# A change to a kernel

A Trainium2 kernel in raw Bass. Each change is traced through the code before it is run; then its result is given, and at the end why.

## The inputs

From the reference program:

~~~python
D_MODEL = 1024
BATCH = 1
SEQ = 512
DEPTH = 2
GRID_W = 64
ROPE_THETA = 500000.0
Q_BLOCK = 128
A_HEADS = 4
A_HEAD_DIM = 64
A_ROT = A_HEAD_DIM // 4
A_Q = A_HEADS * 2 * A_HEAD_DIM
A_K = A_HEADS * 2 * A_HEAD_DIM
A_V = A_HEADS * 2 * A_HEAD_DIM
B_HEADS = 8
B_NOPE = 64
B_ROPE = 32
B_V = 64
B_Q_RANK = 256
B_KV_RANK = 128
C_HEADS = 16
C_HEAD_DIM = 64
C_WIDTH = C_HEADS * C_HEAD_DIM
NA_ROWS = 8
NA_COLS = 16
N_GROUPS = 4
EXPERTS_PER_GROUP = 8
N_EXPERTS = N_GROUPS * EXPERTS_PER_GROUP
TOP_K = 2
D_EXPERT = 512
MOE_BLOCK = 128
DN_ALPHA = (2 * DEPTH) ** 0.25
DN_BETA = (8 * DEPTH) ** -0.25
LN_EPS = 1e-5
RMS_EPS = 1e-6
EVEN_IN = A_Q + A_K + A_V + B_Q_RANK + B_KV_RANK + B_ROPE
EVEN_SPLITS = (A_Q, A_Q + A_K, A_Q + A_K + A_V, A_Q + A_K + A_V + B_Q_RANK,
               A_Q + A_K + A_V + B_Q_RANK + B_KV_RANK)
EVEN_OUT = A_HEADS * 2 * A_HEAD_DIM + B_HEADS * B_V
N_EVEN = (DEPTH + 1) // 2
N_ODD = DEPTH // 2
RET_HEADS = 4
RET_DK = 128
RET_DV = 128
def setup_inputs(seed=0):
    out = dict(first_inputs(seed))
    for name, value in second_inputs(seed + 1).items():
        if name != "x":
            out[name + "_2"] = value
    return out
def setup_inputs(seed=0):
    import zlib
    import numpy as np
    out = dict(_drawn_inputs(seed))
    spreads = {}
    factors = {'even_lam_k2': 3.022,
     'even_subln_g': 4.19,
     'even_q_norm_g': 8.0,
     'even_kv_norm_g': 6.708,
     'odd_rel_bias': 8.0,
     'b_router_group': 7.7,
     'b_router_expert': 4.487,
     'norm_ffn_2': 3.04,
     'gdn_out_gain_2': 6.839,
     'lru_b_a_2': 200.0,
     'lru_b_x_2': 64.0,
     'ffn_conv_b_2': 5.498,
     'norm_final_2': 25.707,
     'lru_conv_b_2': 8.0,
     'lru_w_a_2': 3.055}
    for name, (base, spread) in spreads.items():
        noise = np.random.default_rng([zlib.crc32(name.encode()), seed]).standard_normal(out[name].shape)
        drawn = base * np.exp(spread * noise) if base else spread * noise
        out[name] = __import__('jax').numpy.asarray(drawn.astype(out[name].dtype))
    for name, factor in factors.items():
        out[name] = (out[name] * factor).astype(out[name].dtype)
    return out
~~~

## The kernel

This version passes the check below. Parts that the changes do not touch are left out, as marked.

~~~python
# ... lines 1 to 4 stand in the diff
ALU = mybir.AluOpType
ACT = mybir.ActivationFunctionType
F32 = mybir.dt.float32
F32R = mybir.dt.float32r
U32 = mybir.dt.uint32
I32 = mybir.dt.int32
AX_X = mybir.AxisListType.X
P = 128
D = 1024
S = 512
T = S // P
KD = D // P
BANK = 512
N_BANKS = 8
A_HEADS, A_DIM, A_ROT = 4, 64, 16
A_QKV = A_HEADS * 2 * A_DIM
# ... lines 21 to 24 left out
C_HEADS, C_DIM = 16, 64
# ... lines 26 to 30 left out
EXPERTS = GROUPS * PER_GROUP
# ... lines 32 to 41 left out
BIG = 16896
# ... lines 43 to 50 left out
def shape_constants():
    import numpy as np
    cols, at, n = [], {}, 0
# ... lines 54 to 56 left out
        full = np.zeros((P, a.shape[1]), np.float32)
        full[:a.shape[0]] = a
        cols.append(full)
        at[name] = (n, a.shape[1])
# ... lines 61 to 79 left out
    for name, first, lo, hi in (("mid", 16, 0, SPAN), ("left", 0, 8, SPAN), ("right", GRID_W - 16, 0, SPAN - 8)):
# ... lines 81 to 103 left out
        self.sem, self.seen = sem, {}
    def next(self, eng, k=1):
        self.seen[id(eng)] = self.seen.get(id(eng), 0) + k
        return self.seen[id(eng)]
class Use:
    def __init__(self, bank, n):
        self.bank, self.n = bank, n
class Plan:
    def __init__(self):
        self.uses = [0] * N_BANKS
        self.at = 0
# ... lines 115 to 118 left out
    def take(self, n=1):
        out = []
        for _ in range(n):
            out.append(Use(self.at, self.uses[self.at]))
            self.uses[self.at] += 1
            self.at = (self.at + 1) % N_BANKS
        return out
    def pick(self, bank):
        self.uses[bank] += 1
        return Use(bank, self.uses[bank] - 1)
    def chunk(self, nk, width, cols, dmas=1, split=True):
# ... lines 130 to 136 left out
        self.slot, self.loads, self.freed, self.nth = slot, loads, freed, nth
        self.nk, self.width, self.cols = nk, width, cols
        self.pair = slot // 2
def build(nc, a, out, stages=99):
    table, where = shape_constants()
    ctx = ExitStack()
    with ctx:
        def sb(name, shape, dt=F32):
# ... lines 145 to 154 left out
        big = sb_and_rounded("big", [P, BIG])
        X = sb("X", [P, T, D])
        XH = sb_and_rounded("XH", [P, T, D])
        XT = sb_and_rounded("XT", [P, KD, S])
# ... lines 159 to 170 left out
        ident = k("ident")
# ... lines 172 to 174 left out
        full = [sem(f"bank{i}_full") for i in range(N_BANKS)]
        drained = [sem(f"bank{i}_drained") for i in range(N_BANKS)]
        loaded = [sem(f"slot{i}_loaded") for i in range(4)]
        half_loaded = [sem(f"half{j}_loaded") for j in range(6)]
        rounded = [sem(f"pair{i}_rounded") for i in range(2)]
        split = [sem(f"pair{i}_split") for i in range(2)]
        dve_done = Signal(sem("dve_done"))
# ... lines 182 to 184 left out
        def signal(name):
            if name not in sig:
                sig[name] = Signal(sem(name))
            return sig[name]
# ... lines 189 to 194 left out
        def ps(u):
            return psum[u.bank]
        plan = Plan()
        U, W = {}, {}
# ... lines 199 to 206 left out
        def plan_attention(name, groups, maps, outs):
            U[name] = dict(qk=[None] * groups, s=[], t=[], o=[])
            n = groups * T
            u = U[name]
            def group(g):
                u["qk"][g] = plan.take(2)
            group(0)
            for i in range(n + 3):
                if i < n:
                    u["s"].append(plan.take(maps))
                    if i % T == 2 and i // T + 1 < groups:
                        group(i // T + 1)
                if 2 <= i < n + 2:
# ... lines 220 to 225 stand in the diff
            U[f"moe{l}"] = base
            plan.freed[4] = plan.freed[5] = ("bank", U[f"route{l}"][0])
            plan.freed[1], plan.freed[3] = plan.freed[0], plan.freed[2]
# ... lines 229 to 257 left out
        U["ln20_T"] = plan.take(KD)
        W["qkv"], U["qkv"], U["rel_bias"] = [], [], []
        for i in range(6):
            W["qkv"].append(plan.chunk(KD, BANK, BANK))
            U["qkv"].append([])
            for t in range(T):
                if i == 4:
# ... lines 265 to 272 stand in the diff
        U["ln11_T"] = plan.take(KD)
        plan_moe(1)
        U["rms0_T"] = plan.take(KD)
# ... lines 276 to 387 left out
        plan.freed[2] = ("bank", gdn[T - 1]["o"])
        W["mix_out"].append(plan.chunk(KD, BANK, BANK))
        U["mix_out"].append([plan.pick(b) for b in (4, 6, 7, 5)])
        plan.freed[0], plan.freed[2] = (("bank", us[-1]) for us in U["mix_out"])
        plan.at = 0
# ... lines 393 to 421 left out
        E = carve([("H", (T, EVEN_IN)), ("KC", (T, B_HEADS, B_QK)), ("QKT", (2, 2, S)), ("p", (2, 2, S)), ("WT", (2, 1, T, P))])
        E["QB"] = XT[:, 0:6, :].rearrange("p a b -> p (a b)").rearrange("p (t h d) -> p t h d", t=T, h=B_HEADS)
        E["VB"] = lnp[:, :, :].rearrange("p a b -> p (a b)").rearrange("p (t h d) -> p t h d", t=T, h=B_HEADS)
        E["latT"] = E["p"].rearrange("p a b s -> p (a b) s")
        E["tmp"] = E["QKT"].rearrange("p a b s -> p (a b) s")
        E["p"] = [E["p"][:, 0, :, :], E["p"][:, 1, :, :], ring[:, 3, 0:2 * S].rearrange("p (m s) -> p m s", m=2)]
# ... lines 428 to 436 stand in the diff
        C["left"] = tables[:, 4096:7168].rearrange("p (h k r c) -> p h k r c", h=C_HEADS, k=3, r=NA_ROWS)
# ... lines 438 to 443 stand in the diff
        def band_cols(b):
            return slice(64, 256) if b == 3 else slice(0, BAND_KEYS[b][1])
        def by_fours(ap):
            return ap.rearrange("p (r b c) -> p b r c", r=NA_ROWS, b=T)
        def from_fours(ap):
            return ap.rearrange("p (b r c) -> p b r c", b=T, r=NA_ROWS)
        def bands(ap):
            return ap.rearrange("p (b r c) -> p b r c", b=8, r=NA_ROWS)
        M = carve([("XE", (2, D)), ("XET", (2, KD, CAP)), ("hid", (2, D_EXPERT)), ("HT", (2, KE, CAP)), ("YE", (2, D))], 8192)
        M["XET_lo"] = XH[:, 0:2, 0:KD * CAP].rearrange("p b (k c) -> p b k c", k=KD)
        M["HT_lo"] = XH[:, 2:4, 0:KE * CAP].rearrange("p b (k c) -> p b k c", k=KE)
# ... lines 455 to 486 left out
        def pair(q):
            return slice(2 * q, 2 * q + 2)
        F_ = carve([("act", (KF, S)), ("cg", (2, S)), ("cv", (2, S)), ("hi", (7, S))])
        def act_hi(f):
            if f < 7:
                return F_["hi"][:, f, :]
            if f < 7 + KD:
                return XT[:, f - 7, :]
            return XH[:, :, :].rearrange("p t d -> p (t d)")[:, (f - 7 - KD) * S:(f - 6 - KD) * S]
        x_lo = big[:, 3 * T * D:4 * T * D].rearrange("p (t d) -> p t d", t=T)
# ... lines 497 to 503 stand in the diff
        idx = sb("idx", [P, 2 * T * TOP_K + EXPERTS], U32)
        n_over = sb("n_over", [1, 1], I32)
        chan_at, n_chan = {}, 0
        for name, rows in (("ln1_g", 16), ("ln1_b", 16), ("ln2_g", 16), ("ln2_b", 16), ("norm_mix_2", 16), ("norm_ffn_2", 16),
# ... lines 508 to 531 left out
        def rep(ap, axis, n):
            ap = ap.unsqueeze(axis)
            shape = list(ap.shape)
            shape[axis] = n
            return ap.broadcast_to(shape)
        sums, negmax, rcp = stat(64), stat(64), stat(64)
# ... lines 538 to 562 left out
        def raw(c):
            return slot_kn(c.slot, c.nk, c.width)[:, :, 0:c.cols]
        def hi(c):
            return slot_kn(c.slot + 1, c.nk, c.width)[:, :, 0:c.cols]
# ... lines 567 to 576 left out
        def nth_split(l, e, j, first=False, last=False):
# ... lines 578 to 581 left out
        def one_pass(ap):
            return bass.AP(rounded_view[ap.tensor.name], ap.offset, ap.ap)
        def parts(ap):
            return one_pass(ap).bitcast(F32)
        def pieces(c):
            return [slice(0, c.nk // 2), slice(c.nk // 2, c.nk)]
# ... lines 588 to 604 left out
        def _(sp):
# ... lines 606 to 624 left out
            def load_experts(l):
                n0, freed = W[f"moe{l}"]
                base = U[f"moe{l}"]
                def expert_half(e, j):
                    w = a[("w_gate", "w_up", "w_down")[j // 2]][l][e]
                    v = w.rearrange("(h p k) n -> h p k n", p=P, h=2)
                    sp.dma_start(expert_raw(j), v[j % 2]).then_inc(half_loaded[j], 16)
                def next_gate_up(e):
                    for b, js in ((2, GATE), (3, UP)):
                        sp.wait_ge(full[b], e + (base[b] + 1))
                        for j in js:
                            expert_half(e + 1, j)
                def next_down(e):
                    sp.wait_ge(signal("down_half").sem, e + EXPERTS * l)
                    expert_half(e, DOWN[0])
                    sp.wait_ge(full[6], e + base[6])
                    expert_half(e, DOWN[1])
                for slot, js in ((0, UP + DOWN), (2, GATE))[::1 if l == 0 else -1]:
                    sp.wait_ge(full[freed[slot][1].bank], freed[slot][1].n + 1)
# ... lines 644 to 649 left out
                sp.wait_ge(full[2], base[2] + EXPERTS)
                w = a["w_down"][l][EXPERTS - 1].rearrange("(h p k) n -> h p k n", p=P, h=2)
                for j in DOWN:
                    sp.dma_start(last_down(expert_raw, j), w[j % 2]).then_inc(half_loaded[j - 4], 16)
                with sp.If(overflow(sp) > 0):
                    for b in (2, 3, 6):
                        sp.wait_ge(full[b], base[b] + EXPERTS)
                    def weights(e):
                        for j, name in enumerate(("w_gate", "w_up", "w_down")):
                            nk, n = (KE, D) if j == 2 else (KD, D_EXPERT)
                            sp.dma_start(slot_kn(j, nk, n), a[name][l][e].rearrange("(k p) n -> p k n", p=P)).then_inc(
                                late(l, "loaded"), 16)
                    weights(0)
                    with sp.Fori(1, EXPERTS) as e:
                        sp.wait_ge(late(l, "added"), e * T)
                        weights(e)
                    sp.wait_ge(late(l, "added"), EXPERTS * T)
            def load_ffn(l):
                up = a["ffn_w_up_2"][l].rearrange("(k p) (h n) -> p k h n", p=P, h=2)
                for i, c in enumerate(W[f"ffn{l}_up"]):
                    if c.freed is not None:
                        sp.wait_ge(full[c.freed[1].bank], c.freed[1].n + 1)
                    dst = slot_kn(c.slot).rearrange("p k (h n) -> p k h n", h=2)
                    for h in range(2):
                        sp.dma_start(dst[:, :, h, :], up[:, :, h, i * FF_COLS:(i + 1) * FF_COLS]).then_inc(loaded[c.slot], 16)
# ... lines 675 to 677 left out
            sp.dma_start(X[:, :, :], a["x"][0].rearrange("(t p) d -> p t d", p=P)).then_inc(signal("x_loaded").sem, 16)
# ... lines 679 to 681 left out
            load_cols("even_o", a["even_w_o"][0], D)
            if on(4):
                load_experts(0)
            if on(5):
                first, n = where["hankel"]
                sp.dma_start(hankel, a["shape_table"][:, first:first + n]).then_inc(signal("hankel_loaded").sem, 16)
                load_cols("qkv", a["odd_w_qkv"][0], 3 * D, rows_back=1)
# ... lines 689 to 694 stand in the diff
                        sp.dma_start(C["V2"][i][64 * half:64 * half + 64, :, :], C["H"][rows, half:half + 3, cols]).then_inc(signal(told).sem, 16)
                load_cols("odd_o", a["odd_w_o"][0], D)
            if on(6):
                load_experts(1)
            if on(7):
                load_cols("mix_in", a["ret_gdn_w_in_2"][0], 8 * BANK, rows_back=2, order=MIX_ORDER)
                load_cols("mix_out", a["ret_gdn_w_out_2"][0], D)
# ... lines 702 to 708 left out
            sp.wait_ge(signal("out_ready").sem, signal("out_ready").next(sp, T))
            sp.dma_start(out[0].rearrange("(t p) d -> p t d", p=P), XH[:, :, :]).then_inc(signal("out_stored").sem, 16)
            sp.wait_ge(signal("out_stored").sem, signal("out_stored").next(sp, 16))
        @block.gpsimd
        def _(pool):
# ... lines 714 to 784 left out
            pool.dma_start(expert_rows.rearrange("(n p) d -> p n d", p=P), rep(lnp[:, 0, :], 1, EXPERTS * CAP // P)).then_inc(
# ... lines 786 to 804 left out
            if on(4):
# ... lines 806 to 808 left out
                to_experts(0)
                rows_through(0)
                from_experts(0)
# ... lines 812 to 818 stand in the diff
                    norm_rstd(t)
            if on(6):
                pool.wait_ge(signal("x_normed").sem, signal("x_normed").next(pool, 2 * T))
# ... lines 822 to 830 left out
            if on(7):
# ... lines 832 to 840 left out
                for t, u in enumerate(U["mix_in"][7]):
                    pool.wait_ge(drained[u.bank], u.n + 1)
                    gd = by_head(N_["GD"][:, t, :])
                    pool.tensor_tensor(gd, gd, rep(bcv("gdn_out_gain_2"), 1, GDN_HEADS), ALU.mult).then_inc(signal("gate_gained").sem, 1)
# ... lines 845 to 857 left out
        def _(act):
# ... lines 859 to 876 left out
            def round_chunk(c):
                act.wait_ge(loaded[c.slot], 16 * c.loads)
                for ks in pieces(c):
                    act.activation(one_pass(hi(c)[:, ks, :]), raw(c)[:, ks, :], ACT.Copy).then_inc(rounded[c.pair], 1)
# ... lines 881 to 883 left out
            def rounded_T(name, gain=None, bias=None, gain_at=0):
                for i, u in enumerate(U[name]):
                    act.wait_ge(full[u.bank], u.n + 1)
                    dst = one_pass(XT[:, i, :])
                    if gain is None:
                        act.activation(dst, ps(u)[:, :], ACT.Copy).then_inc(signal("xt_rounded").sem, 1)
                    elif bias is None:
                        act.activation(dst, ps(u)[:, :], ACT.Copy, scale=col(gain, gain_at + i)).then_inc(signal("xt_rounded").sem, 1)
                    else:
                        act.activation(dst, ps(u)[:, :], ACT.Identity, scale=col(gain, gain_at + i), bias=col(bias, gain_at + i)).then_inc(signal("xt_rounded").sem, 1)
            def tiles_T(name):
                for i, u in enumerate(U[name]):
                    t, b = divmod(i, 2)
                    act.wait_ge(full[u.bank], u.n + 1)
                    act.activation(XT[:, 4 * b:4 * b + 4, t * P:(t + 1) * P], ps(u)[:, :].rearrange("p (k c) -> p k c", k=4), ACT.Copy).then_inc(
                        drained[u.bank], 1)
                    act.wait_ge(drained[u.bank], u.n + 1)
            def moments(t):
                act.wait_ge(signal("x_combined").sem, signal("x_combined").next(act))
                act.activation(XH[:, t, :], X[:, t, :], ACT.Copy, accum_out=ssq[:, 16 + t:17 + t]).then_inc(act_done.sem, 1)
                act.wait_ge(act_done.sem, act_done.next(act))
                act.activation(neg_mean[:, t:t + 1], ssq[:, 16 + t:17 + t], ACT.Copy, scale=-1.0 / D).then_inc(act_done.sem, 1)
                act.wait_ge(act_done.sem, act_done.next(act))
                act.activation(XH[:, t, :], X[:, t, :], ACT.Square, bias=neg_mean[:, t:t + 1], accum_out=ssq[:, 20 + t:21 + t]).then_inc(
                    signal("x_moments").sem, 1)
                act.wait_ge(signal("x_moments").sem, signal("x_moments").next(act))
            def rounded_tile(name, t):
                for b in range(2):
                    u = U[name][2 * t + b]
                    act.wait_ge(full[u.bank], u.n + 1)
                    act.activation(one_pass(XT[:, 4 * b:4 * b + 4, t * P:(t + 1) * P]), ps(u)[:, :].rearrange("p (k c) -> p k c", k=4), ACT.Copy).then_inc(
                        signal("xt_rounded").sem, 1)
# ... lines 916 to 926 left out
            def raw_bias(i, t):
                if (i, t) == (5, T - 2):
                    qk_bands(0)
                if i in (1, 2):
                    kk = 4 * (i - 1) + t
                    act.activation(one_pass(bands(x_hi_B[:, kk, :])), parts(grid(XT[:, kk, :])), ACT.Copy).then_inc(signal("hi_banded").sem, 1)
                if (i, t) in ((3, T - 1), (4, 0), (4, 1), (4, 2)):
                    first = 2 * (t + 1) % (2 * T)
                    if first == 0:
                        act.wait_ge(signal("lo_banded").sem, signal("lo_banded").next(act, KD))
                    for j in (first, first + 1):
                        u = U["rel_bias"][j]
                        act.wait_ge(full[u.bank], u.n + 1)
                        act.activation(C["raw"][:, :, j // 2, :, j % 2 * 4:j % 2 * 4 + 4], ps(u)[:, :].rearrange("p (j h r) -> p h r j", j=4, h=C_HEADS), ACT.Copy).then_inc(
                            drained[u.bank], 1)
                        act.wait_ge(drained[u.bank], u.n + 1)
            def qk_bands(g):
                for j, v in enumerate(U["C"]["qk"][g]):
                    act.wait_ge(full[v.bank], v.n + 1)
                    to, by = (from_fours, by_fours) if j == 0 else (bands, grid)
                    act.activation(to(C["QKT"][g % 2][j]), by(ps(v)[:, :]), ACT.Copy).then_inc(drained[v.bank], 1)
            def windows():
                u, n = U["C"], C_HEADS // 2 * T
                for i in range(n + 2):
                    if i < n:
# ... lines 952 to 977 stand in the diff
                def group(g):
                    for j in range(2):
                        v = u["qk"][g][j]
# ... lines 981 to 985 left out
                for i in range(n + 2):
# ... lines 987 to 1000 left out
                    if i >= 2:
                        for o in range(c["outs"]):
# ... lines 1003 to 1006 left out
                            act.activation(buf["WT"][:, (i - 2) % 2, o, :, :].rearrange("p t q -> p (t q)"), ps(v)[:, :], ACT.Copy).then_inc(
# ... lines 1008 to 1016 left out
            def experts(l):
# ... lines 1018 to 1021 left out
                def round_half(e, j):
                    act.wait_ge(half_loaded[j], e * 16 + 16 * (n0[j] + 1))
                    act.activation(one_pass(expert_hi(j)), expert_raw(j), ACT.Copy).then_inc(signal("half_rounded").sem, 1)
# ... lines 1025 to 1032 left out
                def hidden_T(e, half):
                    wait_use(full, 4, e)
                    act.activation(one_pass(M["HT"][:, half, :, :].rearrange("p k c -> p (k c)")), psum[4][:, 0:KE * CAP], ACT.Copy).then_inc(signal("hidden_rounded").sem, 1)
                def out_rows(e, half, n, checked):
                    if checked:
                        act.wait_ge(signal(f"y_stored{half}").sem, n * 16 + 16 * (EXPERTS // 2) * l)
                    for h, b in enumerate((5, 6)):
                        wait_use(full, b, e)
                        act.activation(M["YE"][0:CAP, half, h * BANK:(h + 1) * BANK], psum[b][0:CAP, :], ACT.Copy).then_inc(drained[b], 1)
# ... lines 1042 to 1192 left out
                    if t + 2 < T:
                        moments(t + 2)
            if on(5):
# ... lines 1196 to 1202 stand in the diff
                experts(1)
            if on(7):
                round_chunk(W["mix_in"][0])
# ... lines 1206 to 1208 left out
                for t in range(T):
                    act.wait_ge(signal("x_normed").sem, signal("x_normed").next(act))
                    act.activation(XH[:, t, :], X[:, t, :], ACT.Square, accum_out=ssq[:, t:t + 1]).then_inc(signal("x_ssq").sem, 1)
# ... lines 1212 to 1309 left out
                    act.activation(one_pass(XT[:, 4:8, tokens(t)]), by_head(ps(u)[:, :]), ACT.Copy).then_inc(signal("xt_rounded").sem, 1)
# ... lines 1311 to 1491 left out
        def _(pe):
            def turn(name, src, told, per_tile=True):
                if told is not None:
                    pe.wait_ge(signal(told).sem, signal(told).next(pe, T))
                for i, u in enumerate(U[name]):
                    if u.n:
                        pe.wait_ge(drained[u.bank], u.n)
                    for t in range(T):
                        ins = pe.transpose(ps(u)[:, t * P:(t + 1) * P], src[:, t, i * P:(i + 1) * P], ident)
                    ins.then_inc(full[u.bank], 1)
# ... lines 1502 to 1622 left out
            def feature_rows(ap):
                return lambda t, kk: ap[:, kk, t * P:(t + 1) * P]
# ... lines 1625 to 1639 left out
                        ins = pe.transpose(ps(v)[:, t * P:(t + 1) * P], C["H"][:, t, D * j + P * g:D * j + P * g + P], ident)
                    ins.then_inc(full[v.bank], 1)
            def keep_busy(v, n):
                pe.matmul(ps(v)[:, 0:n], ident, const[:, 0:n], start=True, stop=True)
            def windows():
                u, n = U["C"], C_HEADS // 2 * T
                def scores(i):
                    g, b = band(i)
                    if i % T == 0:
                        for v in u["qk"][g]:
                            pe.wait_ge(drained[v.bank], v.n + 1)
                    k0, nk = BAND_KEYS[b]
                    for m, v in enumerate(u["s"][i]):
                        if v.n:
                            pe.wait_ge(drained[v.bank], v.n)
                        r = slice(C_DIM * m, C_DIM * (m + 1))
# ... lines 1656 to 1677 stand in the diff
                        for w in U["qkv"][4 if i == 0 else 5]:
                            pe.wait_ge(drained[w.bank], w.n + 1)
                    first, second = slice(0, P), slice(0, P)
                    if b == 0:
                        second = slice(0, 64)
                    if b == 3:
                        first = slice(64, P)
                    for m in range(2):
                        cols = slice(P * g + C_DIM * m, P * g + C_DIM * (m + 1))
# ... lines 1687 to 1694 stand in the diff
                        if i % T == 2 and i // T + 1 < C_HEADS // 2:
                            turn_qk(i // T + 1)
                    if 2 <= i < n + 2:
                        turn_weights(i - 2)
                    if i >= 3:
                        weighted(i - 3)
# ... lines 1701 to 1723 left out
                ins = pe.matmul(ps(u)[:, 0:2 * EXPERTS], k("before"), R["M"][:, 2 * q:2 * q + 2, :].rearrange("p t e -> p (t e)"), start=False, stop=True)
                ins.then_inc(full[u.bank], 1)
            def mixer_out(name, turned, l, lo_at=None):
                linear_chunk(W[name][0], U[name][0], turned=turned, lo_at=lo_at)
                c, us = W[name][1], U[name][1]
                normed = f"ln1{l}_T"
                linear_chunk(c, us, tiles=range(T - 1), lo_at=lo_at)
                turn_tile(normed, X, 0, "x_normed")
                linear_chunk(c, us, tiles=(T - 1,), lo_at=lo_at)
                turn_tile(normed, X, 1, "x_normed")
                logits(l, 0)
                turn_tile(normed, X, 2, "x_normed")
                logits(l, 1)
                turn_tile(normed, X, 3, "x_normed")
                logits(l, 2)
                logits(l, 3)
                positions(l, 0)
                positions(l, 1)
# ... lines 1742 to 1876 left out
                    ins = pe.transpose(ps(u)[:, t * P:(t + 1) * P], E["H"][:, t, 3 * A_QKV + j * P:3 * A_QKV + (j + 1) * P], ident)
# ... lines 1878 to 1893 left out
            if on(5):
                first_chunk_by_tile("qkv", "ln20_T", X, "x_normed", feature_rows(x_lo_T))
# ... lines 1896 to 1898 left out
                for t in range(T):
# ... lines 1900 to 1904 left out
                    linear_chunk(W["qkv"][4], U["qkv"][4], tiles=(t,), hi_at=feature_rows(x_hi_B), lo_at=feature_rows(XT))
                linear_chunk(W["qkv"][5], U["qkv"][5], tiles=range(T - 1), hi_at=feature_rows(x_hi_B), lo_at=feature_rows(XT))
                for us in U["qkv"][0:4]:
                    for v in us:
                        pe.wait_ge(drained[v.bank], v.n + 1)
# ... lines 1910 to 1919 stand in the diff
                first_chunk_by_tile("mix_in", "rms0_T", XH, "xh_ready", None)
                def free(u):
                    if u.n:
# ... lines 1923 to 1940 left out
                def ret_scores(h):
# ... lines 1942 to 1944 left out
                    for kc, u in enumerate(r["s"]):
                        free(u)
                        pe.matmul(ps(u)[:, 0:S - kc * P], N_["QKT"][:, h % 2, 1, kc * P:(kc + 1) * P], N_["QKT"][:, h % 2, 0, kc * P:S], start=True, stop=True).then_inc(
# ... lines 1948 to 2215 left out
        def _(dve):
# ... lines 2217 to 2241 left out
                    dve.wait_ge(signal("xt_rounded").sem, signal("xt_rounded").next(dve))
# ... lines 2243 to 2278 left out
                    dve.wait_ge(signal("xt_rounded").sem, signal("xt_rounded").next(dve))
# ... lines 2280 to 2317 left out
            def attention(name, then=None):
                c = att[name]
                u, buf, n = U[name], c["buf"], c["groups"] * T
                for i in range(n + 3):
# ... lines 2322 to 2334 left out
                    if 1 <= i <= n:
# ... lines 2336 to 2338 left out
                        dve.reciprocal(rcp[:, s:s + c["maps"]], sums[:, s:s + c["maps"]]).then_inc(dve_done.sem, 1)
                        dve.wait_ge(dve_done.sem, dve_done.next(dve))
                        if name == "A":
                            p0, p1 = (buf["p"][(i - 1) % 3][:, m, :] for m in range(2))
                            dve.tensor_scalar(p1, p1, rcp[:, s + 1:s + 2], lam[:, 2:3], ALU.mult, ALU.mult).then_inc(
                                dve_done.sem, 1)
                            dve.wait_ge(dve_done.sem, dve_done.next(dve))
                            dve.scalar_tensor_tensor(p0, p0, rcp[:, s:s + 1], p1, ALU.mult, ALU.add).then_inc(
                                signal("mixed").sem, 1)
                            dve.wait_ge(signal("mixed").sem, signal("mixed").next(dve))
                    if i >= 3:
                        g2, t2 = divmod(i - 3, T)
                        for o in range(c["outs"]):
# ... lines 2352 to 2357 left out
                            else:
                                dve.tensor_scalar(c["o"](g2, o, t2), ps(v)[:, 0:c["dv"]], rcp[:, s:s + 1], None, ALU.mult).then_inc(
                                    drained[v.bank], 1)
                                dve.wait_ge(drained[v.bank], v.n + 1)
            def shifted(j):
# ... lines 2363 to 2366 left out
                dve.tensor_copy(C["shift"][:, j % 2, :, :, :], at).then_inc(signal("shift_ready").sem, 1)
            def window_table(name, first, blocks):
                window = k("window_" + name)
                for b in blocks:
                    mask = rep(rep(window[:, 8 * b:8 * b + 8], 1, NA_ROWS), 1, C_HEADS)
                    dve.tensor_tensor(C[name][:, :, b, :, :], C["raw"][:, :, first + b, :, :], mask, ALU.add).then_inc(dve_done.sem, 1)
# ... lines 2373 to 2388 stand in the diff
                            dve.scalar_tensor_tensor(p[:, m, :], ps(v)[:, 0:nk], -C_DIM ** -0.5, table[:, m, :], ALU.mult, ALU.subtract).then_inc(
                                drained[v.bank], 1)
                        for v in u["s"][i]:
                            dve.wait_ge(drained[v.bank], v.n + 1)
# ... lines 2393 to 2417 stand in the diff
                u = U[f"route{l}"][q]
                logits = ps(u)[:, 0:2 * ROUTES].rearrange("p (t r) -> p t r", t=2)
                dve.wait_ge(full[u.bank], u.n + 1)
                dve.tensor_tensor(R["LP"][:, ts, 0:GROUPS], logits[:, :, 0:GROUPS], rep(bg, 1, 2), ALU.add).then_inc(dve_done.sem, 1)
                dve.wait_ge(dve_done.sem, dve_done.next(dve))
                dve.tensor_tensor(R["L"][:, ts, :], logits[:, :, GROUPS:], rep(be, 1, 2), ALU.add).then_inc(drained[u.bank], 1)
# ... lines 2424 to 2431 left out
                dve.tensor_tensor(ohg[:, ts, :], rep(k("iota")[:, 0:GROUPS], 1, 2), rep(grp[:, ts], 2, GROUPS), ALU.is_equal).then_inc(
                    dve_done.sem, 1)
                dve.wait_ge(dve_done.sem, dve_done.next(dve))
                dve.tensor_tensor(R["sel"][:, ts], R["L"][:, ts, :].rearrange("p t (g j) -> p t j g", g=GROUPS), rep(ohg[:, ts, :], 2, PER_GROUP), ALU.mult).then_inc(
# ... lines 2436 to 2446 left out
                dve.scalar_tensor_tensor(ek[:, ts, :], rep(grp[:, ts], 2, TOP_K), float(PER_GROUP), pos2[:, ts, :], ALU.mult, ALU.add).then_inc(
                    dve_done.sem, 1)
                dve.wait_ge(dve_done.sem, dve_done.next(dve))
                dve.tensor_tensor(R["A"][:, ts], rep(rep(k("iota"), 1, TOP_K), 1, 2), rep(ek[:, ts, :], 3, EXPERTS), ALU.is_equal).then_inc(
# ... lines 2451 to 2480 left out
            def slots_and_scores(l):
                u = U[f"route{l}"][3]
                count = ps(u)[:, 2 * EXPERTS:3 * EXPERTS]
                dve.tensor_scalar(R["row"], count, k("slot"), None, ALU.is_gt).then_inc(dve_done.sem, 1)
# ... lines 2485 to 2487 left out
                dve.scalar_tensor_tensor(used, R["row"], -float(NO_ROW), k("row_or_none"), ALU.mult, ALU.add).then_inc(
                    signal("used_ready").sem, 1)
# ... lines 2490 to 2704 left out
            qk = E["H"][:, :, 0:2 * A_QKV].rearrange("p t (g d) -> p t g d", d=A_DIM)
# ... lines 2706 to 2730 left out
            dve.tensor_copy(E["KC"][:, :, :, B_NOPE:], rep(kr, 2, B_HEADS)).then_inc(signal("rope_b").sem, 1)
            dve.wait_ge(signal("rope_b").sem, signal("rope_b").next(dve))
            if on(2):
# ... lines 2734 to 2745 left out
                for t in range(T):
                    ov = XH[:, t, 0:512].rearrange("p (h d) -> p h d", d=128)
                    dve.tensor_tensor(ov, ov, rep(rstd[:, 4 * t:4 * t + 4], 2, 128), ALU.mult).then_inc(dve_done.sem, 1)
# ... lines 2749 to 2772 left out
            if on(5):
# ... lines 2774 to 2781 left out
                for kk in range(KD):
                    dve.tensor_copy(one_pass(bands(XT[:, kk, :])), parts(grid(x_lo_T[:, kk, :]))).then_inc(signal("lo_banded").sem, 1)
                shifted(2)
                shifted(3)
                rest_of_chunk(W["qkv"][5])
                for j in range(4, 2 * T):
                    shifted(j)
                u = U["qkv"][4][T - 1]
                dve.wait_ge(full[u.bank], u.n + 1)
                for u in U["rel_bias"]:
                    dve.wait_ge(drained[u.bank], u.n + 1)
# ... lines 2793 to 2799 stand in the diff
                route(1)
                experts(1)
                rest_of_chunk(W["mix_in"][0])
# ... lines 2803 to 2815 left out
            if on(7):
                cut(ba_hi, ba_w[:, :, :])
                dve.tensor_tensor(one_pass(ba_w[:, :, :]), ba_w[:, :, :], parts(ba_hi), ALU.subtract).then_inc(
# ... lines 2819 to 2845 left out
                def gdn_mask(t):
                    dve.tensor_tensor(G["gm"], rep(k("upto"), 1, GDN_HEADS), rep(gg[:, t, :], 2, P), ALU.mult).then_inc(
                        signal("gm_ready").sem, 1)
                    dve.wait_ge(signal("gm_ready").sem, signal("gm_ready").next(dve))
                def gdn_exponents(t):
# ... lines 2851 to 2857 left out
                    dve.tensor_tensor(gcol8[:, 1, :], cum[:, :, P - 1], gcol8[:, 0, :], ALU.subtract).then_inc(dve_done.sem, 1)
                    dve.wait_ge(dve_done.sem, dve_done.next(dve))
                    dve.tensor_tensor(G["dec"], cum, rep(gcol8[:, 0, :], 2, P), ALU.subtract).then_inc(dve_done.sem, 1)
# ... lines 2861 to 2913 left out
                        dve.tensor_tensor(G["S"], G["S"], rep(decay[:, t, :], 2, P), ALU.mult).then_inc(dve_done.sem, 1)
# ... lines 2915 to 2919 left out
                        dve.tensor_copy(G["S"], by_head(ps(u)[:, :])).then_inc(drained[u.bank], 1)
                    else:
                        dve.tensor_tensor(G["S"], G["S"], by_head(ps(u)[:, :]), ALU.add).then_inc(drained[u.bank], 1)
# ... lines 2923 to 2937 left out
                    dve.wait_ge(signal("xt_rounded").sem, signal("xt_rounded").next(dve))
# ... lines 2939 to 3192 left out
~~~

## The check

Each version is built for the chip and then run in the instruction-level simulator with its race detector on. The run must end, and the outputs must be finite and agree with the reference within bounds. A version can fail by a data race, a semaphore race, a deadlock, NaN or inf, wrong values, a read of memory that it has not written, or a refusal by the build. The simulator fills memory that was never written with NaN and refuses most reads of bytes that still belong to an earlier tile.

## Change 1, to the kernel above

~~~diff
--- before.py
+++ after.py
@@ -1,4 +1,5 @@
 from contextlib import ExitStack
+import itertools
 import math
 import concourse.bass as bass
 from concourse import mybir
@@ -220,6 +221,21 @@
                     u["t"].append(plan.take(outs))
                 if i >= 3:
                     u["o"].append(plan.take(outs))
+        def plan_windows(first):
+            groups, banks = C_HEADS // 2, N_BANKS - 2
+            order = (plan.pick(i % banks) for i in itertools.count(first if first < banks else 0))
+            u = U["C"] = dict(qk=[None] * groups, s=[], t=[])
+            U["o1_T"] = []
+            u["qk"][0] = [next(order), next(order)]
+            for i in range(groups * T + 3):
+                if i < groups * T:
+                    u["s"].append([next(order), next(order)])
+                    if i % T == 2 and i // T + 1 < groups:
+                        u["qk"][i // T + 1] = [next(order), next(order)]
+                if 2 <= i < groups * T + 2:
+                    u["t"].append(next(order))
+                if i >= 3 and i % T == 3 and len(U["o1_T"]) < groups:
+                    U["o1_T"].append(plan.pick(banks + len(U["o1_T"]) % 2))
         def plan_moe(l):
             U[f"route{l}"] = plan.take(T)
             base = list(plan.uses)
@@ -265,8 +281,7 @@
                     U["rel_bias"] += plan.take(2)
                 U["qkv"][i] += plan.take()
             plan.freed[W["qkv"][i].slot] = ("bank", U["qkv"][i][-1])
-        plan_attention("C", C_HEADS // 2, 2, 1)
-        U["o1_T"] = plan.take(KD)
+        plan_windows(U["qkv"][5][T - 1].bank + 1)
         plan.slot = 2
         plan.freed[0] = ("scores", U["C"]["s"][-1][1])
         plan_linear("odd_o", D)
@@ -428,9 +443,10 @@
         C = carve([("H", (T, 3 * D)), ("QKT", (2, S)), ("WT", (2, 2, 2, P))])
         spare_rows = lnp[:, :, :].rearrange("p a b -> p (a b)")
         C["QKT"] = [[spare_rows[:, 1536:2048], big[:, 16384:16896]], [C["QKT"][:, 0, :], C["QKT"][:, 1, :]]]
-        C["p"] = XT[:, 0:3, :].rearrange("p a s -> p (a s)").rearrange("p (i m s) -> p i m s", i=3, m=2)
+        p_early = XH[:, :, :].rearrange("p t d -> p (t d)")[:, 5 * S:8 * S].rearrange("p (i m s) -> p i m s", i=3, m=2)
+        p_late = big[:, 14336:14336 + 3 * S].rearrange("p (i m s) -> p i m s", i=3, m=2)
         C["shift"] = spare_rows[:, 0:1536].rearrange("p (j i r c) -> p j i r c", j=2, i=4, r=12)
-        C["V2"] = [spare_rows[:, 0:1536].rearrange("p (t d) -> p t d", t=3), XT[:, 3:6, :]]
+        C["V2"] = [spare_rows[:, 0:1536].rearrange("p (t d) -> p t d", t=3), C["H"][:, 0:3, 0:BANK]]
         C["raw"] = big[:, 3 * T * D:4 * T * D].rearrange("p (h k r c) -> p h k r c", h=C_HEADS, k=4, r=NA_ROWS)
         tables = ring[:, 0:2, :].rearrange("p a c -> p (a c)")
         C["mid"] = tables[:, 0:4096].rearrange("p (h k r c) -> p h k r c", h=C_HEADS, k=4, r=NA_ROWS)
@@ -438,6 +454,10 @@
         C["right"] = ring[:, 3, 0:3072].rearrange("p (h k r c) -> p h k r c", h=C_HEADS, k=3, r=NA_ROWS)
         def grid(ap):
             return ap.rearrange("p (r b c) -> p b r c", r=NA_ROWS, b=8)
+        def weights(i):
+            return (p_early if i < 3 * T else p_late)[:, i % 3, :, :]
+        def steps_weighted(i):
+            return (T - 1) * (i // T) + i % T + 1
         def band(i):
             g = i // T
             return g, ((0, 1, 2, 3) if g == 0 else (3, 0, 1, 2))[i % T]
@@ -497,7 +517,6 @@
         x_lo_T = big[:, 3 * T * D:4 * T * D].rearrange("p (k s) -> p k s", k=KD)
         hankel = big[:, 16384:16384 + where["hankel"][1]]
         x_hi_B = XH[:, :, :].rearrange("p t d -> p (t d)").rearrange("p (k s) -> p k s", k=KD)
-        o_lo_T = big[:, 0:T * D].rearrange("p (k s) -> p k s", k=KD)
         L_ = carve([("gate", (KD, S)), ("xr", (KD, S)), ("i", (KD, S)), ("w", (2, KD, P)), ("q", (2, S))])
         L_["r"] = lnp[:, :, :].rearrange("p a (b s) -> p (a b) s", b=2)
         expert_rows = nc.dram_tensor("expert_rows", [EXPERTS * CAP, D], F32).ap()
@@ -689,6 +708,9 @@
                 for i, told in ((0, "v2_low"), (1, "v2_high")):
                     for u in U["qkv"][4 + i]:
                         sp.wait_ge(drained[u.bank], u.n + 1)
+                    if i == 1:
+                        u = U["C"]["qk"][3][1]
+                        sp.wait_ge(full[u.bank], u.n + 1)
                     cols = slice(2 * D + BANK * i, 2 * D + BANK * (i + 1))
                     for half in range(2):
                         rows = slice(64 - 64 * half, P - 64 * half)
@@ -812,7 +834,7 @@
                 for t in range(T):
                     moments_rstd(t)
             if on(5):
-                pool.wait_ge(full[U["o1_T"][0].bank], U["o1_T"][0].n + 1)
+                pool.wait_ge(full[U["o1_T"][KD - 1].bank], U["o1_T"][KD - 1].n + 1)
                 norm_params(a["ln1_g"][1], a["ln1_b"][1])
                 clear_rows()
                 for t in range(T):
@@ -952,26 +974,31 @@
                         act.wait_ge(signal("max_ready").sem, signal("max_ready").next(act))
                         g, b = band(i)
                         for m in range(2):
-                            p, j = C["p"][:, i % 3, m, band_cols(b)], 2 * i + m
+                            p, j = weights(i)[:, m, band_cols(b)], 2 * i + m
                             ins = act.activation(p, p, ACT.Exp, bias=negmax[:, j:j + 1], scale=-1.0, accum_out=sums[:, j:j + 1])
                         ins.then_inc(signal("exp_done").sem, 1)
                         if i % T == 2 and g + 1 < C_HEADS // 2:
                             qk_bands(g + 1)
                     if i >= 2:
                         if i >= 4:
-                            act.wait_ge(full[u["o"][i - 4][0].bank], u["o"][i - 4][0].n + 1)
-                        v = u["t"][i - 2][0]
+                            if i % T == 3:
+                                back_to_grid(i // T - 1)
+                            else:
+                                act.wait_ge(signal("weighted").sem, steps_weighted(i - 4))
+                        v = u["t"][i - 2]
                         act.wait_ge(full[v.bank], v.n + 1)
                         act.activation(C["WT"][:, i % 2, :, :, :].rearrange("p m c q -> p (m c q)"), ps(v)[:, :], ACT.Copy).then_inc(
                             drained[v.bank], 1)
-            def back_to_grid(c):
+                c = W["odd_o"][0]
                 act.wait_ge(loaded[c.slot], 16 * c.loads)
-                for i, u in enumerate(U["o1_T"]):
-                    if i % 4 == 0:
-                        ks = pieces(c)[i // 4]
-                        act.activation(one_pass(hi(c)[:, ks, :]), raw(c)[:, ks, :], ACT.Copy).then_inc(rounded[c.pair], 1)
-                    act.wait_ge(full[u.bank], u.n + 1)
-                    act.activation(one_pass(by_fours(XT[:, i, :])), from_fours(ps(u)[:, :]), ACT.Copy).then_inc(signal("xt_rounded").sem, 1)
+                for i, ks in enumerate(pieces(c)):
+                    act.activation(one_pass(hi(c)[:, ks, :]), raw(c)[:, ks, :], ACT.Copy).then_inc(rounded[c.pair], 1)
+                    if i == 0:
+                        back_to_grid(C_HEADS // 2 - 1)
+            def back_to_grid(g):
+                u = U["o1_T"][g]
+                act.wait_ge(full[u.bank], u.n + 1)
+                act.activation(one_pass(by_fours(XT[:, g, :])), from_fours(ps(u)[:, :]), ACT.Copy).then_inc(signal("xt_rounded").sem, 1)
             def attention(name, then=None):
                 c = att[name]
                 u, buf, n = U[name], att[name]["buf"], att[name]["groups"] * T
@@ -1196,7 +1223,6 @@
                 linear("qkv", C["H"], 3 * D, between=raw_bias)
                 act.wait_ge(signal("x_normed").sem, signal("x_normed").next(act, 2 * T))
                 windows()
-                back_to_grid(W["odd_o"][0])
                 round_chunk(W["odd_o"][1])
                 tiles_T("ln11_T")
             if on(6):
@@ -1656,22 +1682,21 @@
                         pe.matmul(ps(v)[:, 0:nk], C["QKT"][g % 2][0][r, b * P:(b + 1) * P], C["QKT"][g % 2][1][r, k0:k0 + nk],
                                   start=True, stop=True).then_inc(full[v.bank], 1)
                 def turn_weights(i):
-                    v = u["t"][i][0]
+                    v = u["t"][i]
                     if v.n:
                         pe.wait_ge(drained[v.bank], v.n)
-                    keep_busy(v, 256)
-                    pe.wait_ge(signal("exp_done").sem, signal("exp_done").next(pe))
+                    keep_busy(v, 128)
+                    pe.wait_ge(signal("p_scaled").sem, signal("p_scaled").next(pe))
                     for m in range(2):
                         for c in range(2):
-                            ins = pe.transpose(ps(v)[:, 256 * m + P * c:256 * m + P * (c + 1)], C["p"][:, i % 3, m, P * c:P * (c + 1)], ident)
+                            ins = pe.transpose(ps(v)[:, 256 * m + P * c:256 * m + P * (c + 1)], weights(i)[:, m, P * c:P * (c + 1)], ident)
                     ins.then_inc(full[v.bank], 1)
                 def weighted(i):
                     g, b = band(i)
-                    v = u["o"][i][0]
-                    if v.n:
+                    v = U["o1_T"][g]
+                    if i % T == 0 and v.n:
                         pe.wait_ge(drained[v.bank], v.n)
-                    keep_busy(v, 128)
-                    pe.wait_ge(drained[u["t"][i][0].bank], u["t"][i][0].n + 1)
+                    pe.wait_ge(drained[u["t"][i].bank], u["t"][i].n + 1)
                     if i in (0, n // 2):
                         told = "v2_low" if i == 0 else "v2_high"
                         pe.wait_ge(signal(told).sem, signal(told).next(pe, 32))
@@ -1687,8 +1712,8 @@
                         for c, rows in enumerate((first, second)):
                             low = slice(cols.start - g // 4 * BANK, cols.stop - g // 4 * BANK)
                             v_rows = C["V2"][g // 4][rows, b - 1 + c, low] if b in (1, 2) else C["H"][rows, (0 if b == 0 else 2) + c, 2 * D + cols.start:2 * D + cols.stop]
-                            ins = pe.matmul(ps(v)[:, C_DIM * m:C_DIM * (m + 1)], C["WT"][rows, i % 2, m, c, :], v_rows, start=(c == 0), stop=(c == 1))
-                    ins.then_inc(full[v.bank], 1)
+                            ins = pe.matmul(ps(v)[C_DIM * m:C_DIM * (m + 1), b * P:(b + 1) * P], v_rows, C["WT"][rows, i % 2, m, c, :], start=(c == 0), stop=(c == 1))
+                    ins.then_inc(full[v.bank] if i % T == T - 1 else signal("weighted").sem, 1)
                 for i in range(n + 3):
                     if i < n:
                         scores(i)
@@ -1910,10 +1935,7 @@
                 turn_qk(0)
                 linear_chunk(W["qkv"][5], U["qkv"][5], tiles=(T - 1,), hi_at=feature_rows(x_hi_B), lo_at=feature_rows(XT))
                 windows()
-                for v in U["C"]["o"][-2:]:
-                    pe.wait_ge(drained[v[0].bank], v[0].n + 1)
-                turn("o1_T", XH, None)
-                mixer_out("odd_o", "o1_T", 1, feature_rows(o_lo_T))
+                mixer_out("odd_o", "o1_T", 1, feature_rows(x_hi_B))
             if on(6):
                 experts(1)
             if on(7):
@@ -2373,16 +2395,16 @@
                     dve.wait_ge(dve_done.sem, dve_done.next(dve))
             def windows():
                 u, n = U["C"], C_HEADS // 2 * T
-                for i in range(n + 3):
+                for i in range(n + 1):
                     if i < n:
                         g, b = band(i)
                         if i == 0:
                             u5 = U["qkv"][5][T - 1]
                             dve.wait_ge(full[u5.bank], u5.n + 1)
                         if i >= 3:
-                            dve.wait_ge(full[u["t"][i - 3][0].bank], u["t"][i - 3][0].n + 1)
+                            dve.wait_ge(full[u["t"][i - 3].bank], u["t"][i - 3].n + 1)
                         nk, j = BAND_KEYS[b][1], 2 * i
-                        p = C["p"][:, i % 3, :, band_cols(b)]
+                        p = weights(i)[:, :, band_cols(b)]
                         table = C[{0: "left", 3: "right"}.get(b, "mid")][:, 2 * g:2 * g + 2].rearrange("p h k r c -> p h (k r c)")
                         for m, v in enumerate(u["s"][i]):
                             dve.wait_ge(full[v.bank], v.n + 1)
@@ -2393,25 +2415,26 @@
                         dve.tensor_reduce(negmax[:, j:j + 2], p, AX_X, ALU.min).then_inc(signal("max_ready").sem, 1)
                         if i < 2:
                             window_table("right", 0, ((0,), (1, 2))[i])
-                    if 1 <= i <= n:
+                    if i >= 1:
                         j = 2 * (i - 1)
+                        p = weights(i - 1)[:, :, band_cols(band(i - 1)[1])]
                         dve.wait_ge(signal("exp_done").sem, signal("exp_done").next(dve))
                         dve.reciprocal(rcp[:, j:j + 2], sums[:, j:j + 2]).then_inc(dve_done.sem, 1)
-                    if i >= 3:
-                        (g, b), j = band(i - 3), 2 * (i - 3)
-                        v = u["o"][i - 3][0]
                         dve.wait_ge(dve_done.sem, dve_done.next(dve))
-                        dve.wait_ge(full[v.bank], v.n + 1)
-                        dve.tensor_tensor(XH[:, b, P * g:P * g + P].rearrange("p (m d) -> p m d", m=2), ps(v)[:, 0:P].rearrange("p (m d) -> p m d", m=2),
-                                          rep(rcp[:, j:j + 2], 2, C_DIM), ALU.mult).then_inc(drained[v.bank], 1)
-            def rest_from_bands(c):
-                for i, u in enumerate(U["o1_T"]):
-                    if i % 4 == 0:
-                        w, h = (f(c)[:, pieces(c)[i // 4], :] for f in (raw, hi))
-                        dve.wait_ge(rounded[c.pair], 2 * c.nth - 1 + i // 4)
-                        dve.tensor_tensor(one_pass(w), w, parts(h), ALU.subtract).then_inc(split[c.pair], 1)
-                    dve.wait_ge(signal("xt_rounded").sem, signal("xt_rounded").next(dve))
-                    dve.tensor_tensor(one_pass(by_fours(o_lo_T[:, i, :])), from_fours(ps(u)[:, :]), parts(by_fours(XT[:, i, :])), ALU.subtract).then_inc(drained[u.bank], 1)
+                        dve.tensor_tensor(p, p, rep(rcp[:, j:j + 2], 2, p.shape[2]), ALU.mult).then_inc(signal("p_scaled").sem, 1)
+                    if i >= 8 and i % T == 0:
+                        rest_from_bands(i // T - 2)
+                c = W["odd_o"][0]
+                for i, ks in enumerate(pieces(c)):
+                    w, h = raw(c)[:, ks, :], hi(c)[:, ks, :]
+                    dve.wait_ge(rounded[c.pair], 2 * c.nth - 1 + i)
+                    dve.tensor_tensor(one_pass(w), w, parts(h), ALU.subtract).then_inc(split[c.pair], 1)
+                    if i == 0:
+                        rest_from_bands(C_HEADS // 2 - 1)
+            def rest_from_bands(g):
+                u = U["o1_T"][g]
+                dve.wait_ge(signal("xt_rounded").sem, signal("xt_rounded").next(dve))
+                dve.tensor_tensor(one_pass(by_fours(x_hi_B[:, g, :])), from_fours(ps(u)[:, :]), parts(by_fours(XT[:, g, :])), ALU.subtract).then_inc(drained[u.bank], 1)
             def choose(l, q):
                 bg, be = bcv("b_router_group")[:, 4 * l:4 * l + 4], bcv("b_router_expert")[:, 32 * l:32 * l + 32]
                 ts = slice(2 * q, 2 * q + 2)
@@ -2793,7 +2816,6 @@
                 window_table("mid", 0, range(4))
                 window_table("left", 1, range(3))
                 windows()
-                rest_from_bands(W["odd_o"][0])
                 rest_of_chunk(W["odd_o"][1])
                 residual("odd_o", ALPHA, norm=True)
             if on(6):
~~~

### Trace

1. Hunks in order.
 - Import of `itertools`.
 - `plan_windows`: scores, q/k turns and weight turns rotate over banks 0 to 5; `o1_T` gets banks 6 and 7 alternately; `u["o"]` goes.
 - The call passes `U["qkv"][5][T - 1].bank + 1`.
 - `C["p"]` leaves XT for `p_early` (XH 2560..4095) and `p_late` (big 14336..15871); `V2[1]` moves to `C["H"][:, 0:3, 0:BANK]`.
 - Helpers `weights`, `steps_weighted`; `o_lo_T` goes.
 - SP waits on `qk[3][1]`; Pool waits on `o1_T[KD - 1]`.
 - ACT: `back_to_grid(g)` runs inside the loop; WT reuse is guarded by `weighted`.
 - PE: turns wait on `p_scaled`; `weighted` writes transposed output into one bank per group; `turn("o1_T", ...)` goes; the lo operand is `x_hi_B`.
 - DVE: scales p in place, loop shortened to n+1, `rest_from_bands(g)` writes `x_hi_B`.

2. Planning against PE order. PE step i does scores(i), turn_qk at i%4==2, turn_weights(i-2), weighted(i-3). The plan picks s, qk, t in that order. `o1_T` is picked at i=3, 7, ..., 31: eight entries, and weighted(0), (4), ..., (28) run at exactly those steps. n=32, so i reaches 34. Counts agree. `pick` and `take` share `uses`, so later `take` calls get correct n.

3. qk[0] is turned before chunk 5's last tile, although planned after it. Could they share a bank? With tile bank b, the start is b+1 if that is below 6, else 0. For b=4 the pair is 5, 0; for b=5, 6 or 7 it is 0, 1. None equals b, so the swap does not reverse two uses of one bank. The earlier uses of those banks are rel_bias or chunk-4/5 tiles; rel_bias 6 and 7 drain in `raw_bias` at (4,2), before ACT's `qk_bands(0)` at (5,2). The drain wait inside `turn_qk` is left out.

4. Does six-bank rotation deadlock? Positions: qk0 0,1; s0 2,3; s1 4,5; s2 6,7; qk1 8,9; t0 10; s3 11,12; t1 13; s4 14,15; t2 16; s5 17,18; t3 19; s6 20,21; qk2 22,23; t4 24; s7 25,26; t5 27; s8 28,29. Each needs the position six earlier drained.
 - t0 needs s1[0]: DVE trip 1. It also needs p_scaled(0), the end of DVE trip 1, fed by ACT's exp 0.
 - s3 needs s1[1] and s2[0]: DVE trips 1 and 2, neither waiting on a t.
 - qk2 needs t2 (ACT trip 4, which wants weighted(0) from PE trip 3) and s5[0] (DVE trip 5, which wants t[2] full from PE trip 4).
 - s7 needs t3 (ACT trip 5, weighted(1) from PE trip 4) and s6[0] (DVE trip 6, t[3] full from PE trip 5).
 - s8 needs qk2: ACT trip 6.
 A group takes 14 positions, so the residues shift but the distance stays six. Every wait points to an earlier PE trip or an earlier issue in the same trip. No cycle.

5. Group banks. weighted(8) at PE trip 11 waits for `o1_T[0]` to drain. DVE does that in `rest_from_bands(0)` at i=8, after ACT's `back_to_grid(0)` at i=7, after weighted(3) at PE trip 6. DVE's last trip is i=32, calling `rest_from_bands(6)`; group 7 follows the loop. ACT's i=31 calls `back_to_grid(6)`, then 7 after the loop. Eight `xt_rounded` increments meet eight DVE waits.

6. WT reuse: ACT trip i overwrites what weighted(i-4) read. `steps_weighted(0)=1`, (1)=2, (2)=3, (4)=4; last use i=33 gives steps_weighted(29)=3*7+1+1=23. PE increments `weighted` on 3 of 4 steps: item 29 is increment 21+2=23. For i%4==3 the item is 4g+3 and `back_to_grid` waits on its `full`. Matched.

7. PSUM numerics. `ps(v)[C_DIM * m:..., b * P:(b + 1) * P]` is 64 by 128, with V as stationary [k, 64] and WT as moving [k, 128]; rows agree on both sides. The question is `start=(c == 0)` clearing bits over the bank. The Trainium skill's PSUM page says only bits clear, over the bank and the written quadrants, and data stays. Each pair c=0, c=1 is adjacent, and m=0 and m=1 lie in different quadrants, so no open sum is broken and finished blocks keep their data. The 64-row and 128-row matmuls that follow one another here share row groups, so no disjoint row tiles meet in this bank. Features land on partitions and tokens at b*128+q, as the removed `turn` produced them.

8. p storage. `p_early` overlays `x_hi_B`, read by PE for chunk 5; DVE at i=0 waits `full[u5.bank]`, the last such read. `p_late` overlays `raw`, last read by DVE's `window_table("right", ...)` at i=1; p_late starts at i=12. carve puts H at 0..12287, QKT to 13311, WT to 14335, so 14336 is clear of them, and 15872 is below QKT's 16384. Reuse waits `full[u["t"][i - 3].bank]`. For b=0 and b=3 the transposes read columns outside the band: those hold old x_hi_B or raw data or, once a slot is reused, an earlier item's p, already written, and `first`/`second` exclude the resulting rows.

9. Scaling. Reciprocal, a dve_done wait, then `tensor_tensor(p, p, ...)` after `exp_done`; 32 reciprocals, 32 waits. PE waits `p_scaled`, 32 increments. rcp index reaches 63 of 64. Dividing p by its row sum before V equals dividing after.

10. `rest_from_bands(g)` writes x_hi_B[:, g, :]; g=5 hits p_early slot 0 at i=28, long after item 11's turn. XT[:, g, :] is written from ACT i=7; PE's XT reads ended with chunk 5, and V2[1] no longer lives there. XH has a rounded view for `one_pass`.

11. V2[1] covers Q columns 0..511 of tiles 0 to 2, that is groups 0 to 3. SP waits on the full of qk[3][1], the j=1 turn, issued after j=0; the skill's TensorE page has matmuls completing in program order. Group 3 turns at PE trip 10, and v2_high is needed at item 16. The source is columns 2560 and up: disjoint.

12. Pool overwrites lnp after `o1_T[7]` fills. PE's V2[0] and even-group QKT reads all precede that. The earlier wait on `o1_T[0]` would have been too soon; the new one is right.

13. Removed PE waits. `mixer_out` relies on `linear_chunk` waiting for U["o1_T"]; those lines are left out. DVE drains each bank only after writing lo, and only after `xt_rounded`, so either wait style keeps its count. rounded and split still get two increments each. PE reads x_hi_B through the odd_o linear; whether `residual(..., norm=True)` scribbles XH is also left out, and the printed ACT stage-5 lines call no `moments`.

14. Names: the local `weights(e)` in load_experts shadows only there; `next` in plan_windows is the builtin; late-defined closures are called after definition.

15. Weighing: no printed line gives a fault. The riskiest new access is the lo half in XH, over p_early and read during odd_o; `full[u["t"][i - 3].bank]` closes the first side, and hidden code in `residual` and `linear_chunk` carries the remaining doubt. The forecast is a pass.

Verdict before the run: it passes the check (chance of passing: 82 in 100).

### Result

The version failed with a data race.

~~~text
PsumBankConflict: PSUM bank conflict (core 0): PE WRITE(bank7) and the earlier PE WRITE(bank7) both use PSUM bank 7, partitions 0-31, and nothing orders them: the earlier instruction is PE instruction #4742 and engine PE is only synchronized with PE instructions through #4741. PSUM collision: two Tensor Engine matmuls from different row tiles (stationary operands at SBUF partitions 64 and 0, tiling mode 64x64) write the same PSUM bank quadrant (partitions 0-63 and 0-63) without ordering. The PE array runs different row tiles of one tiling mode concurrently; on trn2 this is NRT error 1004 (PSUM_COLLISION) at 4 or more fp32 columns per matmul and silently wrong sums at 1-2 columns.
Prior Instruction I-7597 :  PE Matmult wait:S[bank2_drained]>=74 out=[dt.float32@bank7_set+384:[[512, 64], [1, 128]]] in=[dt.float32@big_set+1094656:[[16896, 64], [1, 128]], dt.float32@big_set+1089664:[[16896, 64], [1, 64]]] start_tensor_calc=True stop_tensor_calc=False tile_size=(64, 64) tile_position=(64, 0) 
Current Instruction I-7616 :  PE Matmult out=[dt.float32@bank7_set:[[512, 64], [1, 128]]] in=[dt.float32@big_set+13952:[[16896, 64], [1, 128]], dt.float32@big_set+5248:[[16896, 64], [1, 64]]] start_tensor_calc=False stop_tensor_calc=True tile_size=(64, 64) tile_position=(0, 0) 
~~~

## Trying a fix

Both matmuls in the message belong to `weighted`, writing `o1_T[1]` in bank 7. Instruction I-7597 is the `c=0` product of band 3 (offset 384, `first = slice(64, P)`, tile position (64, 0)). I-7616 is the `c=1` product of band 0 (offset 0, `second = slice(0, 64)`, position (0, 0)). For `g > 0`, `band` gives 3, 0, 1, 2, so items 4 and 5 are neighbours. Item 5 waits only for `drained` of `t[5]`, whose transposes precede `weighted(4)`. The different-width matmuls between do not order the row tiles. The change's `v = U["o1_T"][g]` set this off by putting a whole group in one bank. A repair can separate bands 3 and 0 by a semaphore path. Group 0's order 0, 1, 2, 3 already has one, so every group can take it, without a new wait.

~~~diff
--- before.py
+++ after.py
@@ -461,5 +461,5 @@
         def band(i):
             g = i // T
-            return g, ((0, 1, 2, 3) if g == 0 else (3, 0, 1, 2))[i % T]
+            return g, i % T
         def band_cols(b):
             return slice(64, 256) if b == 3 else slice(0, BAND_KEYS[b][1])
~~~

Band 3 becomes item 4g+3. Before it, ACT trip 4g+4 waits for `weighted` to count item 4g, then drains `t[4g+2]`, which PE awaits. Counts stay as they were. The `right` table is now read until item 31, but ACT's `max_ready` waits precede its rounding into slot 3, and the last scores' drain still covers slot 0. Groups after the first, and the lo half in XH during `odd_o`, have not yet run to the end; left-out lines carry that risk. Chance of passing: 80 in 100.

The patched version passed the check.

The pass confirms the cause and the reordering; the patched version was not run on a chip. The try's sentence that the matmuls between "do not order the row tiles" is shown only for the race detector; for a chip the text below leaves it open. The patch cures the fault by using an existing semaphore path between bands 0 and 3 in every group. No wait is added, and the shared group banks stay. Only the 3, 0, 1, 2 order is given up. That the last scores' drain "still covers slot 0" rests on a left-out load. The printed lines show no second place to mend.

## Why change 1 failed

The rule is in the message and on the Trainium skill's PSUM page: different row tiles of one tiling mode that write one bank and quadrant must be ordered by software. The base kernel gave every item its own `u["o"]` use of a bank and waited for its drain before reuse. Chip harm is unclear: the page gives error 1004 for such writes, but full-row matmuls lie between these two, and the TensorE page has matmuls start and complete in program order.

The trace in hindsight. Step 7 went wrong. It says "The 64-row and 128-row matmuls that follow one another here share row groups, so no disjoint row tiles meet in this bank." It compared only matmuls that follow one another, while the bank is shared by all four bands of a group.

The printed order in `band(i)`, the row slices `first` and `second` and the shared `v = U["o1_T"][g]` were enough to show the pair. The missing order could be counted too: ACT's copy of t[i] follows `turn_weights(i)`, which PE issues before `weighted(i - 1)`, so that wait says nothing of the previous item's matmuls.

Step 15 repeated the error: its "no printed line gives a fault" is false, and it ranked the XH overlay as the riskiest access, which the patched version keeps and passes with. The bank-rotation and counter recounts in steps 4 to 6 hold.

To carry over. When several partial-row matmuls that had separate PSUM banks are merged into one, list the start partition and the row count of each stationary operand and compare every pair in the same bank and quadrant, not only neighbours. For a pair in different row tiles of one tiling mode, such as rows 64 to 127 and rows 0 to 63 here, find the wait or the explicit drain that shows the earlier one complete. A start partition alone does not decide it: band 3's own `c=0` product starts at 64 and its full-row `c=1` product at 0, and the patched version passes with no wait between them.
